# Encoder layer with four token mixers and a sixteen-expert routed feed-forward

A Trainium2 kernel in Tile, and a series of changes to it. Each change is traced through the code, then its result is given.

The kernel normalises 256 tokens of width 2048 and computes attention, HGRN, retention and convolution branches. It projects the result through `w_out` and then runs a mixture of sixteen experts with 64 slots each. Experts go in pairs: `gather` collects each expert's tokens by one-hot matmuls, `gate_up` and `down` stream weights through ring tiles from `wtile`, and `scatter` adds the weighted rows into `accum`. A pair's `scatter` is delayed into the next pair through `pending`. The last pair scatters expert 14 from `before` and expert 15 column block by column block in `last_scatter`, where `bn_stats` also fills `st2` for the closing normalisation. Tile supplies slots and waits, and `manual_schedule` fixes the PE issue order of the last blocks.

## The inputs

The reference program's inputs, by name, type and shape:

~~~text
x: float32 [1, 256, 2048]
emb_ln_g: float32 [2048]
emb_ln_b: float32 [2048]
w_in: float32 [1, 2048, 6912]
attn_sink: float32 [1, 8]
conv_w: float32 [1, 3, 512]
hgrn_lb: float32 [1, 512]
hgrn_norm_g: float32 [1, 512]
ret_decay_logit: float32 [1, 2, 4]
ret_norm_g: float32 [1, 512]
w_out: float32 [1, 2048, 2048]
ln1_g: float32 [1, 2048]
ln1_b: float32 [1, 2048]
router_w: float32 [2048, 16]
router_b: float32 [16]
w_gate: float32 [1, 16, 2048, 1024]
w_up: float32 [1, 16, 2048, 1024]
w_down: float32 [1, 16, 1024, 2048]
ln2_g: float32 [1, 2048]
ln2_b: float32 [1, 2048]
~~~

## The kernel

This version passes the check below. Parts that the changes do not touch are left out, as marked.

~~~python
import math
from contextlib import ExitStack
import concourse.bass as bass
import concourse.tile as tile
from concourse import mybir
from concourse._compat import with_exitstack
from concourse.masks import make_identity
F32 = mybir.dt.float32
F32R = mybir.dt.float32r
BF16 = mybir.dt.bfloat16
I8 = mybir.dt.int8
AF = mybir.ActivationFunctionType
ALU = mybir.AluOpType
AX = mybir.AxisListType
PSUM = bass.MemoryType.PSUM
P = 128
S = 256
D = 2048
KD = D // P
NT = S // P
HEADS = 4
A_HEADS = 8
NE = 16
NG = 4
EG = 4
FE = 1024
CAP = 64
OVF_AT = 4
N_RING_0 = 3
N_RING_A = 11
N_RING_B = 2
N_RING = N_RING_0 + N_RING_A + N_RING_B
WINDOW = 128
LN_EPS = 1e-5
HN_EPS = 1e-6
ALPHA = 2.0 ** 0.25
_SPLIT = dict(a_q=512, a_k=128, a_v=128, c_b=512, c_c=512, c_h=512, g_q=512, g_zf=512, g_zb=512,
              g_i=512, g_o=512, r_q=512, r_k=512, r_v=512, r_g=512)
COL = {}
# ... lines 40 to 43 left out
Y_ATTN, Y_CONV, Y_HGRN, Y_RET = 0, 4, 8, 12
WARM = (12, 12, 3, 3, 22)
AHEAD = (3, 6, 9, 11, 14, 16, 19, 21, 24, 27, 29)
GATHER = {0: ((0, 2), (2, 2)), 2: ((4, 4),), 4: ((8, 4),), 6: ((12, 4),)}
def view(ap, offset, dims):
    return bass.AP(tensor=ap.tensor, offset=ap.offset + offset,
                   ap=[list(ap.ap[0])] + [list(d) for d in dims])
@with_exitstack
def encoder_kernel(ctx, tc, x, emb_ln_g, emb_ln_b, w_in, attn_sink, conv_w, hgrn_lb, hgrn_norm_g,
# ... lines 53 to 55 left out
    V, A, G, T = nc.vector, nc.scalar, nc.gpsimd, nc.tensor
    const = ctx.enter_context(tc.tile_pool(name="const", bufs=1, side="left"))
    stat = ctx.enter_context(tc.tile_pool(name="stat", bufs=4, side="left"))
    acc_pool = ctx.enter_context(tc.tile_pool(name="ps_acc", bufs=4, space=PSUM))
    mix_ps = ctx.enter_context(tc.tile_pool(name="ps_mix", bufs=4, space=PSUM))
    def bank(name):
        return mix_ps.tile([P, 512], F32, name=name, tag="mix")
    def abank(name):
        return acc_pool.tile([P, 512], F32, name=name, tag="acc")
    w_cm = tc.tile_pool(name="wstage", bufs=1, side="left")
    wp = w_cm.__enter__()
    y_cm = tc.tile_pool(name="ypool", bufs=1, side="left")
    yp = y_cm.__enter__()
    ring_0 = ctx.enter_context(tc.tile_pool(name="ring_0", bufs=1, side="right",
                                             reuse_waits="tile"))
    m_cm = tc.tile_pool(name="mixing", bufs=1, side="right")
# ... lines 72 to 79 left out
    def wtile(name):
        if n_ring[0] == N_RING and spare:
            return spare.pop(0)
        i = n_ring[0] % N_RING
        n_ring[0] += 1
        for pool, n in rings:
            if i < n:
                return pool.tile([P, 2048], F32, name=name, tag="w", bufs=n)
            i -= n
    def load_gate_up(e, k0, wi):
        wt = wtile(f"w{wi}_{e}_{k0}").rearrange("p (k f) -> p k f", k=2)
        nc.sync.dma_start(wt, (w_gate, w_up)[wi][0, e, k0 * P:(k0 + 2) * P, :]
                          .rearrange("(k p) f -> p k f", p=P))
        return wt
    def fetch(n):
        for _ in range(n):
            i = len(fetched)
            fetched.append(load_gate_up(0, i // 2 * 2, i % 2))
    x_sb = const.tile([P, NT, D], F32, name="x_sb")
# ... lines 99 to 102 left out
    ident = const.tile([P, P], F32, name="ident")
    make_identity(nc, ident)
    half = const.tile([P, 2 * HEADS], F32, name="half")
    G.memset(half[:], -0.5)
    rows_e = mp.tile([32, P], F32, name="rows_e")
    for i, src in enumerate((emb_ln_g, emb_ln_b)):
        A.dma_start(rows_e[16 * i:16 * i + 16, :], src.rearrange("(k p) -> k p", p=P))
    def wdma(src, k0, c0, n, name):
        raw = wp.tile([P, 2, 512], F32, name=f"raw_{name}", tag="raw", bufs=4)
        nc.sync.dma_start(raw[:, :, :n], src[k0 * P:(k0 + 2) * P, c0:c0 + n]
                          .rearrange("(k p) c -> p k c", p=P))
        return raw
    raws = [wdma(w_in[0], k0, COL["g_zf"], 512, f"g_zf{k0}") for k0 in range(0, 8, 2)]
    NROW = 16 * 4 + 12 + 4 * 3
    rows = const.tile([NROW, P], F32, name="rows")
# ... lines 118 to 123 left out
    dl_bc = const.tile([P, 8], F32, name="dl_bc")
    nc.sync.dma_start(dl_bc[:], ret_decay_logit.rearrange("o a h -> o (a h)").broadcast_to([P, 8]))
    sink_bc = const.tile([P, A_HEADS], F32, name="sink_bc")
    nc.sync.dma_start(sink_bc[:], attn_sink.broadcast_to([P, A_HEADS]))
    rb_bc = const.tile([P, NE], F32, name="rb_bc")
    nc.sync.dma_start(rb_bc[:], router_b.rearrange("(o e) -> o e", o=1).broadcast_to([P, NE]))
    rw_sb = const.tile([P, KD, NE], F32, name="rw_sb")
    nc.sync.dma_start(rw_sb[:], router_w.rearrange("(k p) e -> p k e", p=P))
    def blk(name):
        return mp.tile([P, 1024], F32, name=name, tag="blk", bufs=10)
    def rstd_of(dst, var, eps):
        n = var.shape[-1]
        G.tensor_scalar(dst, var, float(eps), None, op0=ALU.add)
        G.tensor_tensor(out=dst, in0=dst, in1=half[:, :n], op=ALU.pow)
    def affine(i, dst, src, scale, shift):
        if i % 2:
            A.activation(dst, src, AF.Identity, bias=shift, scale=scale)
        else:
            V.tensor_scalar(dst, src, scale, shift, op0=ALU.mult, op1=ALU.add)
    masks = const.tile([P, 7, P], I8, name="masks")
    slot = const.tile([P, CAP], F32, name="slot")
    tri = const.tile([P, P], BF16, name="tri")
    ones_bf = const.tile([P, P], BF16, name="ones_bf")
    ones = const.tile([P, P], F32, name="ones")
    lower = const.tile([P, 4, 4], I8, name="lower")
    cols = const.tile([P, NROW], F32, name="cols")
    lbs = const.tile([P, 4, 4], F32, name="lbs")
    lg = const.tile([P, 8], F32, name="lg")
    dabs = mp.tile([P, 384], F32, name="dabs")
    rpos = mp.tile([P, 384], F32, name="rpos")
    rneg = mp.tile([P, 384], F32, name="rneg")
    def col(base, k):
        return cols[:, base + k:base + k + 1]
    zmask = mp.tile([P, P], I8, name="zmask")
    def level_masks(levels):
        for i in levels:
            m = 1 << i
            mk = masks[:, i, :].rearrange("p (n m) -> p n m", m=m)
            G.affine_select(out=mk, in_=zmask.rearrange("p (n m) -> p n m", m=m),
                            pattern=[[-m, P // m], [0, m]], compare_op=ALU.is_ge, fill=1.0,
                            base=0, channel_multiplier=1)
            G.affine_select(out=mk, in_=mk, pattern=[[m, P // m], [0, m]], compare_op=ALU.is_ge,
                            fill=1.0, base=m - 1, channel_multiplier=-1)
    def router_masks():
        G.iota(slot[:], pattern=[[1, CAP]], base=1, channel_multiplier=0,
               allow_small_or_imprecise_dtypes=True)
        G.memset(ones_bf[:], 1.0)
        G.affine_select(out=tri[:], in_=ones_bf[:], pattern=[[1, P]], compare_op=ALU.is_gt, fill=0.0,
                        base=0, channel_multiplier=-1)
        G.memset(ones[:], 1.0)
        G.affine_select(out=lower[:], in_=zmask[:, :16].rearrange("p (a b) -> p a b", a=4),
                        pattern=[[-1, 4], [1, 4]], compare_op=ALU.is_ge,
                        fill=1.0, base=0, channel_multiplier=0)
    def distances():
        rel = mp.tile([P, 384], F32, name="rel", tag="dec", bufs=2)
        G.iota(rel[:], pattern=[[1, 384]], base=-P, channel_multiplier=-1,
               allow_small_or_imprecise_dtypes=True)
        far = mp.tile([P, 384], F32, name="far", tag="dec", bufs=2)
        G.tensor_scalar(rpos[:], rel[:], 0.0, None, op0=ALU.max)
        G.tensor_scalar(rneg[:], rel[:], -1.0, 0.0, op0=ALU.mult, op1=ALU.max)
        G.tensor_add(dabs[:], rpos[:], rneg[:])
        G.tensor_scalar(far[:], dabs[:], float(WINDOW), 1e30, op0=ALU.is_gt, op1=ALU.mult)
        G.tensor_add(dabs[:], dabs[:], far[:])
    def keep_warm(n):
        pw = bank("pw")
        for _ in range(n):
            T.matmul(pw[:, :P], ident[:], ident[:], start=True, stop=True)
    start = tc.manual_schedule(engines={mybir.EngineType.DVE, mybir.EngineType.Activation})
    start.__enter__()
    cols_e = mp.tile([P, 32], F32, name="cols_e")
    hT_hi = mp.tile([P, KD, S], F32R, name="hT_hi")
    hT_lo = mp.tile([P, KD, S], F32R, name="hT_lo")
    st_e = stat.tile([P, NT, 4, 6], F32, name="st_e", bufs=1)
    mv_e = stat.tile([P, NT, 2], F32, name="mv_e", bufs=1)
    rs_e = stat.tile([P, NT], F32, name="rs_e", bufs=1)
    nmr_e = stat.tile([P, 1], F32, name="nmr_e", bufs=1)
    h32 = {}
    def x_part(t, c):
        return x_sb[:, t, c * 512:(c + 1) * 512]
    def x_stats(t, cs):
        for c in cs:
            V.bn_stats(out=st_e[:, t, c, :], in_=x_part(t, c))
    def x_mean(t):
        V.bn_aggr(out=mv_e[:, t, :], in_=st_e[:, t].rearrange("p a b -> p (a b)"))
        rstd_of(rs_e[:, t:t + 1], mv_e[:, t, 1:2], LN_EPS)
    def x_norm(t, c):
        sl = x_part(t, c)
        if t == 0:
            A.activation(sl, sl, AF.Identity, bias=nmr_e[:], scale=rs_e[:, 0:1])
        else:
            V.tensor_scalar(sl, sl, mv_e[:, 1, 0:1], rs_e[:, 1:2], op0=ALU.subtract, op1=ALU.mult)
    def x_turn(t, c):
        pt = bank(f"pt_x{t}_{c}")
        for j in range(4):
            k = c * 4 + j
            T.transpose(pt[:, j * P:(j + 1) * P], x_sb[:, t, k * P:(k + 1) * P], ident[:])
        h32[t, c] = pt, blk(f"h32_{t}_{c}")[:, :512].rearrange("p (j t) -> p j t", j=4)
    def x_affine(t, c, js, i):
        pt, h = h32[t, c]
        for j in js:
            k = c * 4 + j
            affine(i, h[:, j, :], pt[:, j * P:(j + 1) * P], cols_e[:, k:k + 1],
                   cols_e[:, 16 + k:17 + k])
    def x_hi(t, c, j0=0, n=4):
        k0 = c * 4 + j0
        A.copy(hT_hi[:, k0:k0 + n, t * P:(t + 1) * P], h32[t, c][1][:, j0:j0 + n, :])
    def x_lo(t, c, j0=0, n=4):
        k0 = c * 4 + j0
        (V if t else G).tensor_tensor(out=hT_lo[:, k0:k0 + n, t * P:(t + 1) * P],
                                      in0=h32[t, c][1][:, j0:j0 + n, :],
                                      in1=hT_hi[:, k0:k0 + n, t * P:(t + 1) * P].bitcast(F32),
                                      op=ALU.subtract)
    def w_hi(raw, n, name):
        his = [wp.tile([P, 512], F32R, name=f"hi_{name}_{kk}", tag="hi", bufs=4) for kk in range(2)]
        for kk in range(2):
            A.copy(his[kk][:, :n], raw[:, kk, :n])
        return his
    def w_lo(raw, his, n, name, kks=(0, 1)):
        los = []
        for kk in kks:
            lo = wp.tile([P, 512], F32R, name=f"lo_{name}_{kk}", tag="lo", bufs=4)
            V.tensor_sub(lo[:, :n], raw[:, kk, :n], his[kk][:, :n].bitcast(F32))
            los.append(lo)
        return los
# ... lines 248 to 267 left out
        def w_split(i):
            raw = raws.pop(0) if raws else wdma(w_in[0], 2 * i, COL["g_zf"], 512, f"g_zf{2 * i}")
            hi = w_hi(raw, 512, f"g_zf{2 * i}")
            return hi, w_lo(raw, hi, 512, f"g_zf{2 * i}")
# ... lines 272 to 324 left out
    def constants():
# ... lines 326 to 336 left out
        lt = mp.tile([P, 3, 8], F32, name="lt")
# ... lines 338 to 354 left out
    def pump():
        while tasks:
            try:
                next(tasks[0])
                return
            except StopIteration:
                tasks.pop(0)
    def drain():
        while tasks:
            pump()
    def wload(src, k0, c0, n, name):
        raw = wdma(src, k0, c0, n, name)
        hi = w_hi(raw, n, name)
        return hi, w_lo(raw, hi, n, name)
# ... lines 369 to 393 left out
    y_hi = yp.tile([P, KD, S], F32R, name="y_hi")
    y_lo = yp.tile([P, KD, S], F32R, name="y_lo")
    def split_y(f, src32, n):
        A.copy(y_hi[:, f:f + n, :], src32)
        V.tensor_sub(y_lo[:, f:f + n, :], src32, y_hi[:, f:f + n, :].bitcast(F32))
    def to_y(name, src, f0, gcol):
        y32 = blk(f"y32_{name}").rearrange("p (f s) -> p f s", f=4)
        for fp in range(2):
# ... lines 402 to 415 left out
    def to_tokens(name, acct):
        o = blk(name).rearrange("p (t f) -> p t f", t=NT)
        for t in range(NT):
            A.copy(o[:, t, :], acct[t][:])
        return o
    def silu_gate(name, acct):
        o = blk(f"s_{name}").rearrange("p (t f) -> p t f", t=NT)
        for t in range(NT):
            A.activation(o[:, t, :], acct[t][:], AF.Sigmoid)
            V.tensor_mul(o[:, t, :], o[:, t, :], acct[t][:])
        return o
    QQ = mp.tile([P, 2, HEADS, S], F32, name="QQ", tag="big", bufs=1)
    KK = ring_0.tile([P, 2, HEADS, S], F32, name="KK", tag="w", bufs=N_RING_0)
    TT = []
# ... lines 430 to 469 left out
            def part(arr, j, side):
                return view(arr[:, j, 0, :], side * m, [[2 * m, n2], [1, m]])
            def tot(arr, side, n):
                return view(arr[:, 0, :], side * m, [[2 * m, n2], [0, n]])
# ... lines 474 to 508 left out
    def hgrn_out(gi, sgo):
        yh = blk("yh").rearrange("p (t f) -> p t f", t=NT)
        for b in range(NT):
            po = bank(f"ph_o{b}")
            for h in range(HEADS):
                o = po[:, h * P:(h + 1) * P]
                T.matmul(o, Adiag[:, h, b, :], gi[:, b, h * P:(h + 1) * P], start=True, stop=False)
                T.matmul(o, Aoff[:, h, 1 - b, :], gi[:, 1 - b, h * P:(h + 1) * P], start=False,
                         stop=True)
            ms = stat.tile([P, HEADS], F32, name=f"ms_h{b}", tag="ms")
            sq = mp.tile([P, 512], F32, name=f"sq_h{b}", tag="tmp", bufs=2)
# ... lines 520 to 533 left out
        yield
    tasks.append(hgrn_levels())
    fetch(1)
    _, acct = project("g_i", 0, 512)
# ... lines 538 to 540 left out
    sgo = silu_gate("g_o", acct)
    tasks.append(hgrn_out(gi, sgo))
    def attention(aq, ak, av):
        def scores(g, b):
            sc = blk(f"sc{b}{g}").rearrange("p (h s) -> p h s", h=4)
            ps = [bank(f"ps{b}{g}{j}") for j in range(2)]
            for hp in range(2):
                for j in range(2):
                    T.matmul(ps[j][:, hp * S:(hp + 1) * S],
                             aq[64 * j:64 * j + 64, g * 2 + hp, b * P:(b + 1) * P],
                             ak[64 * j:64 * j + 64, g, :], start=True, stop=True)
            for hp in range(2):
                for j in range(2):
                    h = g * 4 + hp * 2 + j
                    V.scalar_tensor_tensor(out=sc[:, hp * 2 + j, :],
                                           in0=dabs[:, (1 - b) * P:(1 - b) * P + S],
                                           scalar=-8.0 * 2.0 ** (-(h + 1)),
                                           in1=ps[j][:, hp * S:(hp + 1) * S], op0=ALU.mult,
                                           op1=ALU.add)
            mx = stat.tile([P, 4], F32, name=f"mx{b}{g}", tag="mx")
# ... lines 561 to 563 left out
            es = stat.tile([P, 4], F32, name=f"es{b}{g}", tag="es")
# ... lines 565 to 567 left out
            den = stat.tile([P, 4], F32, name=f"den{b}{g}", tag="den")
            for hh in range(4):
                A.activation(sc[:, hh, :], sc[:, hh, :], AF.Exp, bias=mx[:, hh:hh + 1],
                             scale=0.125, accum_out=den[:, hh:hh + 1])
            V.tensor_add(den[:], den[:], es[:])
            V.reciprocal(den[:], den[:])
# ... lines 574 to 576 left out
        def transposed(g, b, sc, pT):
            for hp in range(2):
                pp = bank(f"pp{b}{g}{hp}")
                for hh in range(2):
                    for sb in range(NT):
                        T.transpose(pp[:, (hh * 2 + sb) * P:(hh * 2 + sb + 1) * P],
                                    sc[:, hp * 2 + hh, sb * P:(sb + 1) * P], ident[:])
                V.tensor_copy(pT[hp][:, :, :, b, :], pp.rearrange("p (h s t) -> p h s t", h=2, s=NT))
        def weighted(g, pT):
            po = bank(f"pa{g}")
            for hp in range(2):
                for j in range(2):
                    for sb in range(NT):
                        T.matmul(po[64 * j:64 * j + 64, hp * S:(hp + 1) * S],
                                 av[:, sb, g * 64:(g + 1) * 64],
                                 pT[hp][:, j, sb].rearrange("p b t -> p (b t)"),
                                 start=(sb == 0), stop=(sb == NT - 1))
            split_y(Y_ATTN + 2 * g, po.rearrange("p (f s) -> p f s", f=2), 2)
        held = []
        for g in range(2):
            pT = [blk(f"pT{g}{hp}").rearrange("p (h s b t) -> p h s b t", h=2, s=NT, b=NT)
                  for hp in range(2)]
            for b in range(NT):
# ... lines 600 to 602 left out
                if held:
                    held.pop(0)()
                    yield
                held.append(lambda g=g, b=b, sc=sc, pT=pT: transposed(g, b, sc, pT))
            held.append(lambda g=g, pT=pT: weighted(g, pT))
        yield
        yield
# ... lines 610 to 614 left out
    for i in range(2):
        A.copy(aq[:, 2 * i:2 * i + 2, :].rearrange("p f s -> p (f s)"), accs[i][:])
    accs, _ = project("a_k", 2, 0)
    akv = blk("akv")
    ak = akv[:, :512].rearrange("p (g s) -> p g s", g=2)
    av = akv[:, 512:768].rearrange("p (t f) -> p t f", t=NT)
    vT = akv[:, 768:1024]
    A.copy(vT, accs[0][:, S:2 * S])
    for g in range(2):
        for hf in range(2):
            A.copy(ak[64 * hf:64 * hf + 64, g, :], accs[0][64 * g:64 * g + 64, :S])
    def value_rows():
        pt = bank("pt_v")
        for t in range(NT):
            T.transpose(pt[:, t * P:(t + 1) * P], vT[:, t * P:(t + 1) * P], ident[:])
        A.copy(akv[:, 512:768], pt[:, :S])
        yield
    tasks.append(value_rows())
    tasks.append(attention(aq, ak, av))
    for c in range(4):
        for par, op in ((emb_ln_g, ALU.mult), (emb_ln_b, ALU.add)):
            bc = mp.tile([P, 512], F32, name=f"bc{c}{op}", tag="tmp", bufs=2)
# ... lines 637 to 641 left out
    def ret_scores(rq, rk, Aret):
        for h in range(HEADS):
            dec = mp.tile([P, 384], F32, name=f"dec{h}", tag="dec", bufs=2)
# ... lines 645 to 648 left out
            V.tensor_add(dec[:, P:2 * P], dec[:, P:2 * P], ident[:])
            pr = bank(f"pr{h}")
            for b in range(NT):
                T.matmul(pr[:, b * S:(b + 1) * S], rk[:, h, b * P:(b + 1) * P], rq[:, h, :],
                         start=True, stop=True)
            for b in range(NT):
                V.tensor_mul(Aret[:, h, b, :], pr[:, b * S:(b + 1) * S],
                             dec[:, (1 - b) * P:(1 - b) * P + S])
            yield
    def ret_out(Aret, rv, srg):
        yr = blk("yr").rearrange("p (t f) -> p t f", t=NT)
        for b in range(NT):
            po = bank(f"pr_o{b}")
            for h in range(HEADS):
                o = po[:, h * P:(h + 1) * P]
# ... lines 664 to 666 left out
            st = stat.tile([P, HEADS, 6], F32, name=f"st_r{b}", tag="st")
            mv = stat.tile([P, HEADS, 2], F32, name=f"mv_r{b}", tag="mvh")
            for h in range(HEADS):
                V.bn_stats(out=st[:, h, :], in_=po[:, h * P:(h + 1) * P])
                V.bn_aggr(out=mv[:, h, :], in_=st[:, h, :])
            rs = stat.tile([P, HEADS], F32, name=f"rs_r{b}", tag="ms")
# ... lines 673 to 687 left out
    for i in range(2):
        A.copy(rq[:, 2 * i:2 * i + 2, :].rearrange("p h s -> p (h s)"), accs[i][:])
    accs, _ = project("r_k", 4, 0)
    rk = blk("rk").rearrange("p (h s) -> p h s", h=HEADS)
    for i in range(2):
        A.mul(rk[:, 2 * i:2 * i + 2, :].rearrange("p h s -> p (h s)"), accs[i][:], float(P) ** -0.5)
    Aret = mp.tile([P, HEADS, NT, S], F32, name="Aret", tag="big", bufs=1)
    tasks.append(ret_scores(rq, rk, Aret))
    _, acct = project("r_v", 0, 512)
    rv = to_tokens("rv", acct)
    _, acct = project("r_g", 0, 512)
    srg = silu_gate("r_g", acct)
    tasks.append(ret_out(Aret, rv, srg))
    fetch(1)
    grw = const.tile([P, KD, 2, NE], F32, name="grw")
    rsum = const.tile([P, 2, NE], F32, name="rsum")
    def router_sums():
# ... lines 705 to 708 left out
        ksum = stat.tile([P, 2, NE], F32, name="ksum", tag="ksum", bufs=1)
        V.reduce_sum(ksum[:], grw.rearrange("p k i e -> p i e k"), axis=AX.X)
        yield
        pl = bank("prs")
        T.matmul(pl[:, :2 * NE], ones[:], ksum.rearrange("p i e -> p (i e)"), start=True, stop=True)
        V.tensor_copy(rsum[:, 0, :], pl[:, :NE])
        V.tensor_add(rsum[:, 1, :], pl[:, NE:2 * NE], rb_bc[:])
        yield
    tasks.append(router_sums())
    accs, _ = project("c_c", 4, 0)
    cc = blk("cc").rearrange("p (f s) -> p f s", f=4)
    for i in range(2):
        A.copy(cc[:, 2 * i:2 * i + 2, :].rearrange("p f s -> p (f s)"), accs[i][:])
    accs, _ = project("c_h", 4, 0)
    for i in range(2):
# ... lines 724 to 726 left out
    def convolution():
        for f in range(4):
            w = [col(R_CW, 4 * j + f) for j in range(3)]
            V.tensor_scalar(cv[:, f, 0:1], cc[:, f, 0:1], w[1], None, op0=ALU.mult)
            V.tensor_scalar(cv[:, f, 1:S], cc[:, f, 0:S - 1], w[0], None, op0=ALU.mult)
            V.scalar_tensor_tensor(out=cv[:, f, 1:S], in0=cc[:, f, 1:S], scalar=w[1],
                                   in1=cv[:, f, 1:S], op0=ALU.mult, op1=ALU.add)
            V.scalar_tensor_tensor(out=cv[:, f, 0:S - 1], in0=cc[:, f, 1:S], scalar=w[2],
                                   in1=cv[:, f, 0:S - 1], op0=ALU.mult, op1=ALU.add)
            yield
    tasks.append(convolution())
    accs, _ = project("c_b", 4, 0)
    drain()
# ... lines 740 to 744 left out
    ring_a = ctx.enter_context(tc.tile_pool(name="ring_a", bufs=1, side="right",
                                             reuse_waits="tile"))
    rings.append((ring_a, N_RING_A))
    pre_cm = tc.tile_pool(name="pre", bufs=1, side="right")
    pre = pre_cm.__enter__()
    st1 = const.tile([P, NT, 4, 6], F32, name="st1")
    rlog = const.tile([P, NT, NE], F32, name="rlog")
    strips = const.tile([P, NE], F32, name="strips")
    V.reduce_sum(strips[:], ident.rearrange("p (j e) -> p e j", j=4)[:, :NE, :], axis=AX.X)
    logT = []
    def router_part(n):
        preT = pre.tile([P, NT, 512], F32, name=f"preT{n}", tag="preT")
        for t in range(NT):
            pt = bank(f"ppt{n}{t}")
            for j in range(4):
                T.transpose(pt[:, j * P:(j + 1) * P],
                            x_sb[:, t, n * 512 + j * P:n * 512 + (j + 1) * P], ident[:])
            A.copy(preT[:, t, :], pt[:])
        yield
        if n == 0:
            logT.append(bank("plogT"))
        for j in range(4):
            T.matmul(logT[0][32 * j:32 * j + 32, :S],
# ... lines 768 to 770 left out
    warm = const.tile([P, 1], F32, name="warm")
    A.activation(warm[:], y_hi[:, Y_CONV, 0:1].bitcast(F32), AF.Exp, scale=0.0)
    korder = [8, 10, 12, 14, 0, 2, 4, 6]
    for n in range(4):
        acct = [abank(f"wo{n}_{t}") for t in range(NT)]
        for k0 in korder:
            hi, lo = wload(w_out[0], k0, n * 512, 512, f"o{n}_{k0}")
# ... lines 778 to 793 left out
        for t in range(NT):
            V.bn_stats(out=st1[:, t, n, :], in_=x_sb[:, t, n * 512:(n + 1) * 512])
        tasks.append(router_part(n))
    drain()
    logS = pre.tile([P, NT, 512], F32, name="logS", tag="preT")[:, 0, :S]
    V.tensor_copy(logS, logT[0][:, :S])
    pl = bank("plog")
    for t in range(NT):
        T.matmul(pl[:, t * NE:(t + 1) * NE], logS[:, t * P:(t + 1) * P], strips[:], start=True,
                 stop=True)
    keep_warm(WARM[4])
    pre_cm.__exit__(None, None, None)
    y_cm.__exit__(None, None, None)
    w_cm.__exit__(None, None, None)
    ring_b = ctx.enter_context(tc.tile_pool(name="ring_b", bufs=1, side="left", reuse_waits="tile"))
    rings.append((ring_b, N_RING_B))
    mo = ctx.enter_context(tc.tile_pool(name="moe", bufs=2, side="left", reuse_waits="tile"))
    mv1 = const.tile([P, NT, 2], F32, name="mv1")
    for t in range(NT):
        V.bn_aggr(out=mv1[:, t, :], in_=st1[:, t].rearrange("p a b -> p (a b)"))
    rs1 = const.tile([P, NT], F32, name="rs1")
    rstd_of(rs1[:], mv1[:, :, 1], LN_EPS)
    nmr1 = const.tile([P, NT], F32, name="nmr1")
    V.scalar_tensor_tensor(out=nmr1[:], in0=mv1[:, :, 0], scalar=-1.0, in1=rs1[:], op0=ALU.mult,
                           op1=ALU.mult)
    def bc_last(ap2, n):
        return ap2.rearrange("p (a o) -> p a o", o=1).to_broadcast([P, ap2.shape[-1], n])
    rt = const.tile([P, 4, NT], F32, name="rt")
# ... lines 822 to 827 left out
    def rows_norm(c):
        for t in range(NT):
            sl = x_sb[:, t, c * 512:(c + 1) * 512]
            A.activation(sl, sl, AF.Identity, bias=nmr1[:, t:t + 1], scale=rs1[:, t:t + 1])
# ... lines 832 to 839 left out
    prob = const.tile([P, NT, NE], F32, name="prob")
    V.tensor_tensor(out=prob[:], in0=rlog[:], in1=bc_last(rt[:, 1, :], NE), op=ALU.mult)
    cmp2 = mo.tile([P, 512], F32, name="cmp2", tag="hh")
    cmp_a, cmp_b = [cmp2[:, 128 * i:128 * i + 128].rearrange("p (n a b) -> p n a b", a=4, b=4)
                    for i in range(2)]
    def ranks(dst, vals, n):
        other = view(vals, 0, [[4, n], [0, 4], [1, 4]])
        mine = view(vals, 0, [[4, n], [1, 4], [0, 4]])
        V.tensor_tensor(out=cmp_a[:, :n], in0=other, in1=mine, op=ALU.is_gt)
        V.tensor_tensor(out=cmp_b[:, :n], in0=other, in1=mine, op=ALU.is_ge)
        V.copy_predicated(cmp_a[:, :n], view(lower[:], 0, [[0, n], [4, 4], [1, 4]]), cmp_b[:, :n])
        V.reduce_sum(dst, cmp_a[:, :n], axis=AX.X)
    probg = prob.rearrange("p t (g e) -> p (t g) e", g=NG)
    rank = const.tile([P, 8, 4], F32, name="rank")
    ranks(rank[:], prob[:, 0, :], 8)
    comb = const.tile([P, 8, 4], F32, name="comb")
# ... lines 856 to 858 left out
    gsc = const.tile([P, 8], F32, name="gsc")
    V.reduce_sum(gsc[:], comb[:], axis=AX.X)
    grank = const.tile([P, 2, 4], F32, name="grank")
    ranks(grank[:], gsc[:], 2)
    sel = const.tile([P, 8, 4], BF16, name="sel")
    gr8 = bc_last(grank.rearrange("p t g -> p (t g)"), 4)
    V.scalar_tensor_tensor(out=sel[:], in0=gr8, scalar=0.5, in1=rank[:], op0=ALU.is_lt, op1=ALU.mult)
    sel_te = sel.rearrange("p (t g) e -> p t (g e)", t=NT)
    pp = bank("ppos")
    T.matmul(pp[:, :NE], tri[:], sel_te[:, 0, :], start=True, stop=True)
    T.matmul(pp[:, NE:2 * NE], ones_bf[:], sel_te[:, 0, :], start=True, stop=False)
    T.matmul(pp[:, NE:2 * NE], tri[:], sel_te[:, 1, :], start=False, stop=True)
    T.matmul(pp[:, 2 * NE:3 * NE], ones_bf[:], sel_te[:, 0, :], start=True, stop=False)
    T.matmul(pp[:, 2 * NE:3 * NE], ones_bf[:], sel_te[:, 1, :], start=False, stop=True)
    V.scalar_tensor_tensor(out=rank[:], in0=gr8, scalar=0.5, in1=rank[:], op0=ALU.is_lt,
                           op1=ALU.mult)
    sel32 = rank.rearrange("p (t g) e -> p t (g e)", t=NT)
    posm = const.tile([P, NT, NE], F32, name="posm")
    V.scalar_tensor_tensor(out=posm[:], in0=pp[:, :2 * NE].rearrange("p (t e) -> p t e", t=NT),
                           scalar=1.0, in1=sel32, op0=ALU.add, op1=ALU.mult)
    def gather(pr):
        hot = mo.tile([P, NT, 2, CAP], F32, name=f"hot{pr}", tag="hot", bufs=3)
        V.tensor_tensor(out=hot[:], in0=view(slot[:], 0, [[0, NT], [0, 2], [1, CAP]]),
                        in1=view(posm[:, 0, :], 2 * pr, [[NE, NT], [1, 2], [0, CAP]]),
                        op=ALU.is_equal)
        xg = mo.tile([P, KD, P], F32, name=f"xg{pr}", tag="xg")
        def rows_of(k0, n=4):
            pt = bank(f"pg{pr}_{k0}")
            for j in range(n):
                k = k0 + j
                for t in range(NT):
                    T.matmul(pt[:, j * P:(j + 1) * P], x_sb[:, t, k * P:(k + 1) * P],
                             hot[:, t].rearrange("p e s -> p (e s)"), start=(t == 0),
                             stop=(t == NT - 1))
            for j in range(n):
                k = k0 + j
                affine(j, xg[:, k, :], pt[:, j * P:(j + 1) * P], col(R_1G, k), col(R_1B, k))
        return hot, xg, rows_of
    def gate_up(e, xg, before=None):
        ei = e % 2
        pgu = [abank(f"p{n}{e}") for n in ("g", "u")]
        for k0 in range(0, KD, 2):
            if before is not None:
                before(k0)
            for wi in range(2):
                i = k0 + wi
                wt = fetched[i] if e == 0 and i < len(fetched) else load_gate_up(e, k0, wi)
                for kk in range(2):
                    k = k0 + kk
                    for hf in range(2):
                        T.matmul(pgu[wi][64 * hf:64 * hf + 64, :], xg[:, k, ei * CAP:(ei + 1) * CAP],
                                 wt[:, kk, hf * 512:(hf + 1) * 512], start=(k == 0),
                                 stop=(k == KD - 1))
        return pgu
    hot, xg, rows_of = gather(0)
    accum = mo.tile([P, NT, D], F32, name="accum_w", tag="accum", bufs=1)
    spare += [mo.tile([P, D], F32, name="yy_w", tag="yy", bufs=1)[:],
              mo.tile([P, D], F32, name="xg_w", tag="xg")[:], accum[:, 0, :], accum[:, 1, :]]
# ... lines 917 to 923 left out
    cmax = const.tile([P, 1], F32, name="cmax")
    V.reduce_max(cmax[:], pp[:, 2 * NE:3 * NE], axis=AX.X)
    cmax_i = const.tile([P, 1], mybir.dt.int32, name="cmax_i")
    V.tensor_copy(cmax_i[:], cmax[:])
    crest = const.tile([P, NT, NE], F32, name="crest")
    V.scalar_tensor_tensor(out=crest[:], in0=posm[:], scalar=CAP + 0.5, in1=comb_te, op0=ALU.is_gt,
                           op1=ALU.mult)
    def bcast_row(name, base, c):
        pb = bank(name)
        for j in range(4):
            r = base + c * 4 + j
            T.matmul(pb[:, j * P:(j + 1) * P], ident[:NROW, r:r + 1].to_broadcast([NROW, P]),
                     rows[:], start=True, stop=True)
        return pb
    def start_accum():
        for c in range(4):
            sl = slice(c * 512, (c + 1) * 512)
            pb = bcast_row(f"b1g{c}", R_1G, c)
            for t in range(NT):
                V.scalar_tensor_tensor(out=accum[:, t, sl], in0=x_sb[:, t, sl], scalar=ALPHA,
                                       in1=pb[:], op0=ALU.mult, op1=ALU.mult)
            pb = bcast_row(f"b1b{c}", R_1B, c)
            for t in range(NT):
                V.scalar_tensor_tensor(out=accum[:, t, sl], in0=pb[:], scalar=ALPHA,
                                       in1=accum[:, t, sl], op0=ALU.mult, op1=ALU.add)
    eid = const.tile([P, NE], F32, name="eid")
    G.iota(eid[:], pattern=[[1, NE]], base=0, channel_multiplier=0,
           allow_small_or_imprecise_dtypes=True)
    def overflow(t, ht):
        for c in range(4):
            pt = bank(f"opt{t}{c}")
            for j in range(4):
                k = c * 4 + j
# ... lines 957 to 960 left out
        cur = const.tile([P, 1], F32, name=f"ocur{t}")
        V.memset(cur[:], 0.0)
        with tc.For_i(0, NE, 1) as e:
            oh = mo.tile([P, NE], F32, name=f"ooh{t}", tag="ct")
            ce = mo.tile([P, 1], F32, name=f"oce{t}", tag="ct")
# ... lines 966 to 969 left out
            hid = mo.tile([P, 8, P], F32, name=f"ohid{t}", tag="yy", bufs=1)
            def ow(src, name):
                wt = mo.tile([P, 512], F32, name=name, tag="hh")
                nc.sync.dma_start(wt.rearrange("p (o f) -> p o f", o=1),
                                  src.rearrange("o p f -> p o f"))
                return wt
            for fh in range(2):
                pgu = [abank(f"op{n}{t}{fh}") for n in ("g", "u")]
                for k in range(KD):
                    for wi, w in ((0, w_gate), (1, w_up)):
                        wt = ow(w[0, bass.ds(e, 1), k * P:(k + 1) * P, fh * 512:(fh + 1) * 512],
                                f"ow{t}{wi}_{fh}_{k}")
                        for f in range(4):
                            T.matmul(pgu[wi][:, f * P:(f + 1) * P], wt[:, f * P:(f + 1) * P],
                                     ht[:, k, :], start=(k == 0 and f == 0), stop=(k == KD - 1),
                                     skip_group_check=True)
                hv = hid[:, fh * 4:fh * 4 + 4, :].rearrange("p f s -> p (f s)")
                A.activation(hv, pgu[0][:], AF.Sigmoid)
                V.tensor_mul(hv, hv, pgu[0][:])
                V.tensor_mul(hv, hv, pgu[1][:])
            for c in range(4):
                po = bank(f"opo{t}{c}")
                for f in range(8):
                    wt = ow(w_down[0, bass.ds(e, 1), f * P:(f + 1) * P, c * 512:(c + 1) * 512],
                            f"owd{t}{c}{f}")
                    T.matmul(po[:], hid[:, f, :], wt[:], start=(f == 0), stop=(f == 7))
                sl = accum[:, t, c * 512:(c + 1) * 512]
                V.scalar_tensor_tensor(out=sl, in0=po[:], scalar=ce[:, 0:1], in1=sl, op0=ALU.mult,
                                       op1=ALU.add)
    def hidden(e, pgu):
        hh = mo.tile([P, 512], F32, name=f"hh{e}", tag="hh")
        A.activation(hh[:], pgu[0][:], AF.Sigmoid)
        V.tensor_mul(hh[:], hh[:], pgu[0][:])
        V.tensor_mul(hh[:], hh[:], pgu[1][:])
        pt = bank(f"pht{e}")
        for j in range(4):
            T.transpose(pt[:, j * P:(j + 1) * P], hh[:, j * P:(j + 1) * P], ident[:])
        hT = mo.tile([P, 4, P], F32, name=f"hT{e}", tag="hT", bufs=1)
        A.copy(hT.rearrange("p j s -> p (j s)"), pt[:])
        return hT
    def down(e, hT, yy):
        p0 = 64 * (e % 2)
        pd = [abank(f"pd{b}{e}") for b in range(2)]
        for fc in range(8):
            wt = wtile(f"wd_{e}_{fc}")
            nc.sync.dma_start(wt[:], w_down[0, e, fc * P:(fc + 1) * P, :])
            hf, j = fc // 4, fc % 4
            for b in range(2):
                for dh in range(2):
                    T.matmul(pd[b][64 * dh:64 * dh + 64, :], hT[:, j, 64 * hf:64 * hf + 64],
                             wt[:, (2 * b + dh) * 512:(2 * b + dh + 1) * 512], start=(fc == 0),
                             stop=(fc == 7))
        for b in range(2):
            for dh in range(2):
                dst = yy[p0:p0 + 64, (2 * b + dh) * 512:(2 * b + dh + 1) * 512]
                (A.copy if dh else V.tensor_copy)(dst, pd[b][64 * dh:64 * dh + 64, :])
    def weights_of(pr, hot, dup=None):
        hc = mo.tile([P, NT, 2, CAP], F32, name=f"hc{pr}{dup}", tag="hot", bufs=3)
        for i in range(2):
            e = i if dup is None else dup
            V.tensor_tensor(out=hc[:, :, i, :], in0=hot[:, :, e, :],
                            in1=view(comb[:, 0, :], 2 * pr + e, [[NE, NT], [0, CAP]]), op=ALU.mult)
        pt = bank(f"pct{pr}{dup}")
        for t in range(NT):
            T.transpose(pt[:, t * P:(t + 1) * P], hc[:, t].rearrange("p e s -> p (e s)"), ident[:])
        ct = mo.tile([P, S], F32, name=f"ct{pr}{dup}", tag="ct")
        V.tensor_copy(ct[:], pt[:, :S])
        return ct
    def scatter(name, ct, yy, n):
        for c in range(4):
            for t in range(NT):
                ps = bank(f"psc{name}_{t}{c}")
                T.matmul(ps[:], ct[:n, t * P:(t + 1) * P], yy[:n, c * 512:(c + 1) * 512], start=True,
                         stop=True)
                sl = accum[:, t, c * 512:(c + 1) * 512]
                V.tensor_add(sl, sl, ps[:])
    NP = NE // 2
    pending = None
    for pr in range(NP):
        if pr == OVF_AT:
            scatter(*pending)
            pending = None
            n_max = nc.values_load(cmax_i[0:1, 0:1])
            with tc.If(n_max > CAP):
                ht = mo.tile([P, KD, P], F32, name="ohT", tag="xg")
                for t in range(NT):
                    overflow(t, ht)
        lastp = pr == NP - 1
        if pr > 0:
            pgu = gate_up(2 * pr, xg)
        ct = weights_of(pr, hot, 0 if lastp else None)
        hT = hidden(2 * pr, pgu)
        if pending is not None:
            scatter(*pending)
        yy = mo.tile([P, D], F32, name=f"yy{pr}", tag="yy", bufs=1)
        down(2 * pr, hT, yy)
        if pr == 0:
            accum = mo.tile([P, NT, D], F32, name="accum", tag="accum", bufs=1)
            start_accum()
        if lastp:
            g2b2 = []
            def before(k0):
                if k0 == 4:
                    scatter("l0", ct, yy, 64)
                elif k0 in (8, 12):
                    gb = wtile(f"ln2_{k0}")
                    for i in range(4):
                        pb = bcast_row(f"b2{k0}{i}", R_2G if k0 == 8 else R_2B, i)
                        A.copy(gb[:, i * 512:(i + 1) * 512], pb[:])
                    g2b2.append(gb)
            pgu = gate_up(2 * pr + 1, xg, before)
            ct = weights_of(pr, hot, 1)
        else:
            pgu = gate_up(2 * pr + 1, xg)
            hot_n, xg_n, rows_of = gather(pr + 1)
            for k0 in range(0, KD, 4):
                rows_of(k0)
        hT = hidden(2 * pr + 1, pgu)
        if not lastp:
            down(2 * pr + 1, hT, yy)
            pending = (f"{pr}", ct, yy, P)
            hot, xg = hot_n, xg_n
    e = NE - 1
    st2 = const.tile([P, NT, 8, 6], F32, name="st2")
    blocks = [(0, 512), (512, 512), (1024, 512), (1536, 256), (1792, 256)]
    wl = []
    for c0, w in blocks:
        for q in range(2):
            wt = wtile(f"wl_{c0}{q}")[:, :4 * w].rearrange("p (k f) -> p k f", k=4)
            nc.sync.dma_start(wt, w_down[0, e, q * 512:(q + 1) * 512, c0:c0 + w]
                              .rearrange("(k p) f -> p k f", p=P))
            wl.append(wt)
    def last_scatter(c0, w, pd):
        hw = w // 2
        yl = mo.tile([P, 512], F32, name=f"yl{c0}", tag="hh")[:, :hw]
        A.copy(yl, pd[:, :hw])
        for dh in range(2):
            ps = bank(f"psl{c0}{dh}")
            for t in range(NT):
                T.matmul(ps[:, t * hw:(t + 1) * hw], ct[64 * dh:64 * dh + 64, t * P:(t + 1) * P],
                         yl[64 * dh:64 * dh + 64, :], start=True, stop=True)
            sl = accum[:, :, c0 + dh * hw:c0 + (dh + 1) * hw]
            V.tensor_add(sl, sl, ps[:, :w].rearrange("p (t f) -> p t f", t=NT))
        for i in range(c0 // S, (c0 + w) // S):
            for t in range(NT):
                V.bn_stats(out=st2[:, t, i, :], in_=accum[:, t, i * S:(i + 1) * S])
    pds = [abank(f"pdl{c0}") for c0, _ in blocks[:4]]
    pds.append(pds[3])
    with tc.manual_schedule(engines={mybir.EngineType.PE}):
        for i in range(2 * len(blocks)):
            b, q = i // 2, i % 2
            hw = blocks[b][1] // 2
            p0 = P if b == 4 else 0
            for j in range(4):
                for dh in range(2):
                    T.matmul(pds[b][64 * dh:64 * dh + 64, p0:p0 + hw],
                             hT[:, j, 64 * q:64 * q + 64], wl[i][:, j, dh * hw:(dh + 1) * hw],
                             start=(q == 0 and j == 0), stop=(q == 1 and j == 3))
            if q == 0 and b > 0:
                last_scatter(*blocks[b - 1], pds[b - 1])
        last_scatter(*blocks[4], pds[4][:, P:])
    mv2 = const.tile([P, NT, 2], F32, name="mv2")
    for t in range(NT):
        V.bn_aggr(out=mv2[:, t, :], in_=st2[:, t].rearrange("p a b -> p (a b)"))
    rs2 = const.tile([P, NT], F32, name="rs2")
    rstd_of(rs2[:], mv2[:, :, 1], LN_EPS)
    nmr2 = const.tile([P, NT], F32, name="nmr2")
    V.scalar_tensor_tensor(out=nmr2[:], in0=mv2[:, :, 0], scalar=-1.0, in1=rs2[:], op0=ALU.mult,
                           op1=ALU.mult)
    for c, t in ((0, 0), (0, 1), (1, 0), (1, 1), (2, 0), (3, 0), (3, 1), (2, 1)):
        if True:
            cs = slice(c * 512, (c + 1) * 512)
            sl = accum[:, t, cs]
            if 2 * c + t < 5:
                A.activation(sl, sl, AF.Identity, bias=nmr2[:, t:t + 1], scale=rs2[:, t:t + 1])
                V.tensor_mul(sl, sl, g2b2[0][:, cs])
                G.tensor_add(sl, sl, g2b2[1][:, cs])
            else:
                V.scalar_tensor_tensor(out=sl, in0=sl, scalar=mv2[:, t, 0:1], in1=g2b2[0][:, cs],
                                       op0=ALU.subtract, op1=ALU.mult)
                V.scalar_tensor_tensor(out=sl, in0=sl, scalar=rs2[:, t:t + 1], in1=g2b2[1][:, cs],
                                       op0=ALU.mult, op1=ALU.add)
            (nc.sync if t else A).dma_start(out[0, t * P:(t + 1) * P, cs], sl)
_INS = ['x', 'emb_ln_g', 'emb_ln_b', 'w_in', 'attn_sink', 'conv_w', 'hgrn_lb', 'hgrn_norm_g',
        'ret_decay_logit', 'ret_norm_g', 'w_out', 'ln1_g', 'ln1_b', 'router_w', 'router_b',
        'w_gate', 'w_up', 'w_down', 'ln2_g', 'ln2_b']
def kernel(**inputs):
    import numpy as np
# ... lines 1158 to 1161 left out
    for name in _INS:
        a = np.ascontiguousarray(inputs[name])
        arrays[f"in_{name}"] = a
        args.append(nc.dram_tensor(f"in_{name}", a.shape, mybir.dt.from_np(a.dtype),
                                   kind="ExternalInput").ap())
    args.append(nc.dram_tensor("out_0", (1, S, D), F32, kind="ExternalOutput").ap())
# ... lines 1168 to 1172 left out
~~~

## The check

Each version is built for the chip and then run in the instruction-level simulator with its race detector on. The run must end, and the outputs must be finite and agree with the reference within bounds. A version can fail by a data race (a PSUM bank conflict among them), a semaphore race, a deadlock, NaN or inf, wrong values, a read of memory that it has not written, or a refusal by the build. The simulator fills memory that was never written with NaN and refuses most reads of bytes that still belong to an earlier tile. Tile gives a tile its slot at its first write; tiles of one tag take their slots in the order in which the code first writes them, while other ready work may be reordered; a deadlock over slots is found when the kernel is built.

## Change 1, to the kernel above

~~~diff
--- before.py
+++ after.py
@@ -1104,12 +1104,17 @@
         yl = mo.tile([P, 512], F32, name=f"yl{c0}", tag="hh")[:, :hw]
         A.copy(yl, pd[:, :hw])
         for dh in range(2):
-            ps = bank(f"psl{c0}{dh}")
+            if dh == 0 or w == 512:
+                ps = bank(f"psl{c0}{dh}")
+                f0 = 0
             for t in range(NT):
-                T.matmul(ps[:, t * hw:(t + 1) * hw], ct[64 * dh:64 * dh + 64, t * P:(t + 1) * P],
+                T.matmul(ps[:, t * S + f0:t * S + f0 + hw],
+                         ct[64 * dh:64 * dh + 64, t * P:(t + 1) * P],
                          yl[64 * dh:64 * dh + 64, :], start=True, stop=True)
-            sl = accum[:, :, c0 + dh * hw:c0 + (dh + 1) * hw]
-            V.tensor_add(sl, sl, ps[:, :w].rearrange("p (t f) -> p t f", t=NT))
+            f0 += hw
+            if f0 == S:
+                sl = accum[:, :, c0 + (dh + 1) * hw - S:c0 + (dh + 1) * hw]
+                V.tensor_add(sl, sl, ps.rearrange("p (t f) -> p t f", t=NT))
         for i in range(c0 // S, (c0 + w) // S):
             for t in range(NT):
                 V.bn_stats(out=st2[:, t, i, :], in_=accum[:, t, i * S:(i + 1) * S])
~~~

The change lets a 256-wide block in `last_scatter` collect both `dh` halves in one `ps` bank and add them to `accum` with a single `V.tensor_add`. Two things are to be checked: whether the matmuls of the two 64-row halves of `ct` and `yl` may write one bank, and whether `f0` reaches `S` only when every `ps` column read is written and matches its `accum` column.

Each matmul here contracts 64 partitions. `ct[64 * dh:64 * dh + 64, t * P:(t + 1) * P]` and `yl[64 * dh:64 * dh + 64, :]` start at partition 0 for `dh` 0 and at partition 64 for `dh` 1, which are different row tiles of the array. Every output covers all 128 partitions of `ps`. In a 512-wide block each `dh` calls `bank`. In the block at 1536 the test `dh == 0 or w == 512` is false for `dh` 1, so one bank takes columns 0–127 and 256–383 from `dh` 0, then 128–255 and 384–511 from `dh` 1.

No other engine's work lies between these matmuls, and `manual_schedule` fixes only issue order. The Trainium skill, "PSUM — Partial Sum Buffer", says that row tiles cannot access one bank at once and that software must synchronise them; disjoint columns do not help. Nothing does so here.

`f0` is 128 after `dh` 0 and 256 after `dh` 1, all 512 columns are filled, and `sl` is `c0` to `c0 + 256`. The indices hold, but the two halves race on the bank.

Verdict: it fails with a data race.

Result: the version failed with a data race.

~~~text
PsumBankConflict: PSUM bank conflict (core 0): PE WRITE(psl15360_9952) and the earlier PE WRITE(psl15360_9952) both use PSUM bank 4, partitions 0-31, and nothing orders them: the earlier instruction is PE instruction #4989 and engine PE is only synchronized with PE instructions through #4987. PSUM collision: two Tensor Engine matmuls from different row tiles (stationary operands at SBUF partitions 0 and 64, tiling mode 64x128) write the same PSUM bank quadrant (partitions 0-127 and 0-127) without ordering. The PE array runs different row tiles of one tiling mode concurrently; on trn2 this is NRT error 1004 (PSUM_COLLISION) at 4 or more fp32 columns per matmul and silently wrong sums at 1-2 columns. Order the two with a semaphore wait, or put them on different banks. (neuron-cc's scheduler fences such pairs, in a pass concourse does not run; Tile serializes the accesses to each PSUM bank.)
[cut]
~~~

## Change 2, to the kernel above

~~~diff
--- before.py
+++ after.py
@@ -1090,44 +1090,38 @@
             pending = (f"{pr}", ct, yy, P)
             hot, xg = hot_n, xg_n
     e = NE - 1
-    st2 = const.tile([P, NT, 8, 6], F32, name="st2")
-    blocks = [(0, 512), (512, 512), (1024, 512), (1536, 256), (1792, 256)]
+    st2 = const.tile([P, NT, 4, 6], F32, name="st2")
     wl = []
-    for c0, w in blocks:
+    for c in range(4):
         for q in range(2):
-            wt = wtile(f"wl_{c0}{q}")[:, :4 * w].rearrange("p (k f) -> p k f", k=4)
-            nc.sync.dma_start(wt, w_down[0, e, q * 512:(q + 1) * 512, c0:c0 + w]
+            wt = wtile(f"wl_{c}{q}").rearrange("p (k f) -> p k f", k=4)
+            nc.sync.dma_start(wt, w_down[0, e, q * 512:(q + 1) * 512, c * 512:(c + 1) * 512]
                               .rearrange("(k p) f -> p k f", p=P))
             wl.append(wt)
-    def last_scatter(c0, w, pd):
-        hw = w // 2
-        yl = mo.tile([P, 512], F32, name=f"yl{c0}", tag="hh")[:, :hw]
-        A.copy(yl, pd[:, :hw])
+    def last_scatter(c, pd):
+        yl = mo.tile([P, 512], F32, name=f"yl{c}", tag="hh")[:, :S]
+        A.copy(yl, pd[:, :S])
         for dh in range(2):
-            ps = bank(f"psl{c0}{dh}")
+            ps = bank(f"psl{c}{dh}")
             for t in range(NT):
-                T.matmul(ps[:, t * hw:(t + 1) * hw], ct[64 * dh:64 * dh + 64, t * P:(t + 1) * P],
+                T.matmul(ps[:, t * S:(t + 1) * S], ct[64 * dh:64 * dh + 64, t * P:(t + 1) * P],
                          yl[64 * dh:64 * dh + 64, :], start=True, stop=True)
-            sl = accum[:, :, c0 + dh * hw:c0 + (dh + 1) * hw]
-            V.tensor_add(sl, sl, ps[:, :w].rearrange("p (t f) -> p t f", t=NT))
-        for i in range(c0 // S, (c0 + w) // S):
-            for t in range(NT):
-                V.bn_stats(out=st2[:, t, i, :], in_=accum[:, t, i * S:(i + 1) * S])
-    pds = [abank(f"pdl{c0}") for c0, _ in blocks[:4]]
-    pds.append(pds[3])
+            sl = accum[:, :, c * 512 + dh * S:c * 512 + (dh + 1) * S]
+            V.tensor_add(sl, sl, ps.rearrange("p (t f) -> p t f", t=NT))
+        for t in range(NT):
+            V.bn_stats(out=st2[:, t, c, :], in_=accum[:, t, c * 512:(c + 1) * 512])
+    pds = [abank(f"pdl{c}") for c in range(4)]
     with tc.manual_schedule(engines={mybir.EngineType.PE}):
-        for i in range(2 * len(blocks)):
-            b, q = i // 2, i % 2
-            hw = blocks[b][1] // 2
-            p0 = P if b == 4 else 0
+        for i in range(8):
+            c, q = i // 2, i % 2
             for j in range(4):
                 for dh in range(2):
-                    T.matmul(pds[b][64 * dh:64 * dh + 64, p0:p0 + hw],
-                             hT[:, j, 64 * q:64 * q + 64], wl[i][:, j, dh * hw:(dh + 1) * hw],
-                             start=(q == 0 and j == 0), stop=(q == 1 and j == 3))
-            if q == 0 and b > 0:
-                last_scatter(*blocks[b - 1], pds[b - 1])
-        last_scatter(*blocks[4], pds[4][:, P:])
+                    T.matmul(pds[c][64 * dh:64 * dh + 64, :S], hT[:, j, 64 * q:64 * q + 64],
+                             wl[i][:, j, dh * S:(dh + 1) * S], start=(q == 0 and j == 0),
+                             stop=(q == 1 and j == 3))
+            if q == 0 and c > 0:
+                last_scatter(c - 1, pds[c - 1])
+        last_scatter(3, pds[3])
     mv2 = const.tile([P, NT, 2], F32, name="mv2")
     for t in range(NT):
         V.bn_aggr(out=mv2[:, t, :], in_=st2[:, t].rearrange("p a b -> p (a b)"))
~~~

The change replaces the five uneven final blocks with four of 512 columns, with one 512-wide `bn_stats` per block and token tile. Two things are to be checked: whether the eight `wl` tiles can get ring slots while both `g2b2` tiles stay live, and whether `st2`, now four entries per token tile, is fully written and gives `bn_aggr` the mean and variance of the whole row.

`before` requests `ln2_8`, `gate_up` then loads four tiles for `k0` 8 and 10, and `ln2_12` follows five requests after `ln2_8`. `wtile` deals by `n_ring[0] % N_RING`, and neighbouring indices share a pool of 3, 11 or 2 slots. Two requests five apart cannot both land in the pool of 3 or of 2, so the pinned pair leaves at least two, nine and one slots. Every weight tile in the rings is freed by PE matmuls. The `wl` DMAs are written in the order in which the `i` loop reads them, one tile per step, so no freeing matmul waits for a later tile.

`last_scatter` runs for `c` 0 to 2 inside the loop and for 3 after it. With two `t` each, eight `V.bn_stats` calls fill all 2 × 4 entries. Before them, two `V.tensor_add` calls cover the block's two 256-column halves, each from its own `ps` bank with all 512 columns written, and Tile orders them through `accum`. Four disjoint chunks of 512 have equal counts and make up 2048 columns, so `V.bn_aggr` yields the whole row's mean and variance.

Verdict: it passes the check.

Result: the version passed the check.

## Change 3, on top of change 2

~~~diff
--- before.py
+++ after.py
@@ -1061,8 +1061,9 @@
         hT = hidden(2 * pr, pgu)
         if pending is not None:
             scatter(*pending)
-        yy = mo.tile([P, D], F32, name=f"yy{pr}", tag="yy", bufs=1)
-        down(2 * pr, hT, yy)
+        if not lastp:
+            yy = mo.tile([P, D], F32, name=f"yy{pr}", tag="yy", bufs=1)
+            down(2 * pr, hT, yy)
         if pr == 0:
             accum = mo.tile([P, NT, D], F32, name="accum", tag="accum", bufs=1)
             start_accum()
~~~

The change allocates `yy` and calls `down` for the even expert only when the pair is not the last. Two things are to be checked: whether the `yy` that `scatter("l0", ct, yy, 64)` reads holds the rows that belong with that `ct`, and whether the ring slots that `wtile` hands out still suffice with eight fewer tiles requested before `ln2_8` and `ln2_12`.

`ct = weights_of(pr, hot, 0 if lastp else None)` runs in pair 7 with `dup` 0, so `view(comb[:, 0, :], 2 * pr + e, [[NE, NT], [0, CAP]])` starts at column 14 and `ct` holds expert 14's slots and weights. With `if not lastp:` the name `yy` is not bound again in that pair. It still means pair 6's tile, where `down(2 * pr, hT, yy)` with `p0` 0 put expert 12's output in rows 0–63.

No later tile of tag `yy` is written, so `scatter("l0", ct, yy, 64)` reads valid rows that belong to another expert. Tokens in expert 14's 64 slots receive expert 12's output under expert 14's weights. Expert 14's `hT` is read by nobody before `hT = hidden(2 * pr + 1, pgu)` replaces the name.

Dropping the eight `wd_14_` requests moves every later ring index by eight. `ln2_8` and `ln2_12` stay five requests apart, so each pool keeps a free slot, and the `wl` tiles are read in request order. The rings suffice; `accum` holds wrong sums.

Verdict: it gives wrong values.

Result: the version gave wrong values.

~~~text
output 0 (1, 256, 2048): relative error 8.663e-02 (under 2e-2 is asked for); farthest at (0, 126, 719): 2.6946418285369873 for 38.12868881225586
~~~

## Change 4, on top of change 2

~~~diff
--- before.py
+++ after.py
@@ -1039,7 +1039,7 @@
         for c in range(4):
             for t in range(NT):
                 ps = bank(f"psc{name}_{t}{c}")
-                T.matmul(ps[:], ct[:n, t * P:(t + 1) * P], yy[:n, c * 512:(c + 1) * 512], start=True,
+                T.matmul(ps[:], ct[:, t * P:(t + 1) * P], yy[:, c * 512:(c + 1) * 512], start=True,
                          stop=True)
                 sl = accum[:, t, c * 512:(c + 1) * 512]
                 V.tensor_add(sl, sl, ps[:])
~~~

The change makes every matmul in `scatter` contract over all 128 partitions of `ct` and `yy` instead of the first `n`. Two things are to be checked: whether rows 64 to 127 of the last pair's `yy` are written before `scatter("l0", ct, yy, 64)` reads them, and whether rows 64 to 127 of that call's `ct` make those rows contribute nothing to `accum`.

`yy` has tag `yy` with `bufs=1`, so pair 7's tile takes over pair 6's bytes at its first write. In pair 7 `down(2 * pr, hT, yy)` runs for expert 14, where `p0 = 64 * (e % 2)` is 0, and its four copies fill rows 0–63 across 2048 columns. The only writer of rows 64–127, `down(2 * pr + 1, hT, yy)`, sits under `if not lastp:` and is skipped. Those rows still belong to pair 6's tile, holding expert 13's output. `before(4)` calls `scatter("l0", ct, yy, 64)`, and `yy[:, c * 512:(c + 1) * 512]` now ignores `n` and reads them, which is a refused read.

`weights_of(pr, hot, 0)` uses `e = dup` for both `i`, so rows 64–127 of `ct` repeat expert 14's weights and are not zeros. This is a second fault: a chip would add expert 13's old rows under expert 14's weights. The read is met first, because the matmul must fetch its operands before any product reaches `accum`. The calls through `pending` pass `n` = 128 and are unaltered.

Verdict: it reads memory that it has not written, or goes out of bounds.

Result: the version read memory that it had not written, or went out of bounds.

~~~text
RuntimeError: Attempt to read data for sbuf tensor yy7_9563 (id: 1490) accessed memory that's potentially conflicting with
  - yy6_9149 (line 1064, id: 1433)
~~~

## Change 5, to the kernel above

~~~diff
--- before.py
+++ after.py
@@ -1069,9 +1069,7 @@
         if lastp:
             g2b2 = []
             def before(k0):
-                if k0 == 4:
-                    scatter("l0", ct, yy, 64)
-                elif k0 in (8, 12):
+                if k0 in (8, 12):
                     gb = wtile(f"ln2_{k0}")
                     for i in range(4):
                         pb = bcast_row(f"b2{k0}{i}", R_2G if k0 == 8 else R_2B, i)
~~~

The change deletes the `k0 == 4` branch of `before`, so the last pair no longer calls `scatter("l0", ct, yy, 64)`. Two things are to be checked: whether `last_scatter`, with the `ct` from `weights_of(pr, hot, 1)`, covers both experts of the last pair, and whether `accum` holds the contribution of all sixteen experts when `bn_stats` fills `st2`.

`weights_of(pr, hot, 1)` takes `e = dup` = 1 for both values of `i`, and with `pr` 7 it reads column 15 of `comb` twice. Both 64-row halves of the resulting `ct` therefore carry expert 15's weights. `last_scatter` multiplies `ct[64 * dh:64 * dh + 64, t * P:(t + 1) * P]` by the matching half of `yl`. That comes from the `pds` banks, built with `w_down[0, e, ...]` and `e = NE - 1`; `dh` selects a column half of the block. Only expert 15 is covered.

Pair `pr` sets `pending` under `if not lastp:`, so pairs 0 to 6 are queued. Pair 3's tuple is scattered at `pr == OVF_AT`, the others in the next pair, and pair 6's in pair 7 before the new `yy` exists. That adds experts 0 to 13. Expert 14's output is written by `down(2 * pr, hT, yy)` into rows 0–63 of pair 7's `yy`, and no remaining call reads that tile.

When `V.bn_stats` reads `accum`, it holds fifteen of sixteen contributions, so tokens in expert 14's 64 slots lack a term.

Verdict: it gives wrong values.

Result: the version gave wrong values.

~~~text
output 0 (1, 256, 2048): relative error 6.210e-02 (under 2e-2 is asked for); farthest at (0, 126, 719): 14.478182792663574 for 38.12868881225586
~~~
